# A change to a kernel

A Trainium2 kernel in raw Bass. Each change is traced through the code before it is run; then its result is given, and at the end why.

## The inputs

From the reference program:

~~~python
D_MODEL = 1024
BATCH = 1
SEQ = 512
DEPTH = 1
DEC_BATCH = 8
DEC_SEQ = 4
PAST_LEN = 1024
PAGE_SIZE = 128
HEAD_DIM = 64
FOX_HEADS = 8
DSW_HEADS = 8
FOX_W = FOX_HEADS * HEAD_DIM
DSW_W = DSW_HEADS * HEAD_DIM
DSW_WINDOWS = (128, 512, 2048)
DSW_DILATIONS = (1, 4, 16)
DSW_TAPS = DSW_WINDOWS[0] // DSW_DILATIONS[0] + 1
DSW_MAX_WINDOW = max(DSW_WINDOWS)
FFN_HIDDEN = ((8 * D_MODEL + 3 * 256 - 1) // (3 * 256)) * 256
Q_BLOCK = 128
ROPE_THETA = 10000.0
RMS_EPS = 1e-6
SCALE = HEAD_DIM ** -0.5
FORGET_BIAS_BASE = 2.0
IN_SIZES = (FOX_W, FOX_W, FOX_W, FOX_HEADS, DSW_W, DSW_W, DSW_W, D_MODEL, D_MODEL)
IN_COLS = sum(IN_SIZES)
kernel_name = "fox_dilated_window_hybrid_step"
_drawn_inputs = setup_inputs
def setup_inputs(seed: int = 0) -> dict:
    key = jax.random.key(seed)
    ks = iter(jax.random.split(key, 32))
    f32 = jnp.float32
    def nrm(shape, scale=1.0):
        return scale * jax.random.normal(next(ks), shape, f32)
    n_pages = PAST_LEN // PAGE_SIZE
    n_phys = (5 * DEC_BATCH * n_pages + 3) // 4
    win = min(DSW_MAX_WINDOW, PAST_LEN)
    inp = {}
    inp["x_prompt"] = nrm((BATCH, SEQ, D_MODEL))
    inp["x_sample"] = nrm((DEC_BATCH, DEC_SEQ, D_MODEL))
    inp["cache_k_fox"] = nrm((DEPTH, n_phys, PAGE_SIZE, FOX_HEADS, HEAD_DIM))
    inp["cache_v_fox"] = nrm((DEPTH, n_phys, PAGE_SIZE, FOX_HEADS, HEAD_DIM))
    inp["cache_logf_fox"] = jax.nn.log_sigmoid(
        FORGET_BIAS_BASE + 2.0 * jax.random.uniform(next(ks), (DEPTH, n_phys, PAGE_SIZE, FOX_HEADS), f32)
        + nrm((DEPTH, n_phys, PAGE_SIZE, FOX_HEADS), 0.5))
    inp["state_k_dsw"] = nrm((DEPTH, DEC_BATCH, win, DSW_HEADS, HEAD_DIM))
    inp["state_v_dsw"] = nrm((DEPTH, DEC_BATCH, win, DSW_HEADS, HEAD_DIM))
    inp["page_table"] = jax.random.permutation(next(ks), n_phys)[:DEC_BATCH * n_pages].reshape(
        DEC_BATCH, n_pages).astype(jnp.int32)
    inp["norm1_g"] = 1.0 + nrm((DEPTH, D_MODEL), 0.02)
    inp["w_in"] = nrm((DEPTH, D_MODEL, IN_COLS), D_MODEL ** -0.5)
    inp["b_f"] = FORGET_BIAS_BASE + 2.0 * jax.random.uniform(next(ks), (DEPTH, FOX_HEADS), f32)
    inp["q_norm_fox"] = 1.0 + nrm((DEPTH, HEAD_DIM), 0.02)
    inp["k_norm_fox"] = 1.0 + nrm((DEPTH, HEAD_DIM), 0.02)
    inp["q_norm_dsw"] = 1.0 + nrm((DEPTH, HEAD_DIM), 0.02)
    inp["k_norm_dsw"] = 1.0 + nrm((DEPTH, HEAD_DIM), 0.02)
    inp["w_o_fox"] = nrm((DEPTH, FOX_W, D_MODEL), FOX_W ** -0.5)
    inp["w_o_dsw"] = nrm((DEPTH, DSW_W, D_MODEL), DSW_W ** -0.5)
    inp["w_out"] = nrm((DEPTH, D_MODEL, D_MODEL), D_MODEL ** -0.5)
    inp["norm2_g"] = 1.0 + nrm((DEPTH, D_MODEL), 0.02)
    inp["w_gate"] = nrm((DEPTH, D_MODEL, FFN_HIDDEN), D_MODEL ** -0.5)
    inp["w_up"] = nrm((DEPTH, D_MODEL, FFN_HIDDEN), D_MODEL ** -0.5)
    inp["w_down"] = nrm((DEPTH, FFN_HIDDEN, D_MODEL), FFN_HIDDEN ** -0.5)
    return inp
def setup_inputs(seed=0):
    import zlib
    import numpy as np
    out = dict(_drawn_inputs(seed))
    spreads = {}
    factors = {'cache_logf_fox': 3.939,
     'norm1_g': 2.825,
     'q_norm_fox': 8.0,
     'k_norm_fox': 2.821,
     'q_norm_dsw': 8.0,
     'k_norm_dsw': 3.01,
     'norm2_g': 3.91}
    for name, (base, spread) in spreads.items():
        noise = np.random.default_rng([zlib.crc32(name.encode()), seed]).standard_normal(out[name].shape)
        drawn = base * np.exp(spread * noise) if base else spread * noise
        out[name] = __import__('jax').numpy.asarray(drawn.astype(out[name].dtype))
    for name, factor in factors.items():
        out[name] = (out[name] * factor).astype(out[name].dtype)
    return out
~~~

## The kernel

This version passes the check below. Parts that the changes do not touch are left out, as marked.

~~~python
import concourse.bass as bass
from concourse import mybir
from contextlib import ExitStack
D, TP, DB, DS = 1024, 512, 8, 4
TS = DB * DS
T = TP + TS
HALF = T // 2
KT = D // 128
HD, H = 64, 8
W = H * HD
NPAIR = W // 128
FFN, KF = 2816, 22
PAST, PAGE = 1024, 128
NPG = PAST // PAGE
# ... lines 15 to 18 left out
NDW = 5
NALL = NPG + NDW
NKF = 3
SF, SD = NPG * 128 + DS, DS + NDW * 128
# ... lines 23 to 25 left out
PASSES = ((0, 0), (0, 1), (1, 0))
COL_F, COL_G = 3 * W, 3 * W + H + 3 * W
BLOCKS = [W, 0, 3 * W + H + W, 3 * W + H, 2 * W, 3 * W + H + 2 * W]
# ... lines 29 to 35 stand in the diff
    ds = bass.ds
    ctx = ExitStack()
    with ctx:
        ctx.enter_context(nc.allow_non_contiguous_dma(reason="small parameter vectors"))
        names = set()
        def sem(name):
            return ctx.enter_context(nc.semaphore(name))
# ... lines 43 to 45 left out
        cur = [0]
# ... lines 47 to 51 left out
        def put(shape, at=None, part=128):
            n = 1
            for s in shape:
                n *= s
            if at is None:
                at = cur[0]
                cur[0] += n + -n % 8
            assert at + n <= ARENA, (at, n)
            count[0] += 1
            return shaped(nc.alloc_sbuf_tensor_at(f"buffer{count[0]}", [part, n], f32, offset=arena_at + 4 * at)[:, :], shape)
# ... lines 62 to 72 left out
        tri = cp[:, C_TRI:C_TRI + 128]
# ... lines 74 to 78 left out
        SEL = cur[0]
# ... lines 80 to 82 left out
        dswb = put([SD], SEL)
# ... lines 84 to 93 left out
        rstd = put([T])
# ... lines 95 to 99 left out
        GRat = cur[0]
        lfa = put([5, H])
        Ks = put([2, NPAIR, TS], cur[0])
        negcT = put([TP], part=8)
        Qs = put([2, DB, NPAIR, 2, DS])
        mx = put([4, 1])
        negm = put([4, 1])
        rs = put([4, 1])
# ... lines 108 to 113 stand in the diff
        X2f = put_r("x_split", [2 * KT * T + 96], X2at)
        X2 = X2f[:, 0:2 * KT * T].rearrange("p (a k n) -> p a k n", a=2, k=KT)
        Z = cur[0]
        rows = put([4, 5, W], Z)
        xrow = put([5, D], Z)
        WQ = put([2, 4, W], Z + 10240)
        sq = put([2, T], Z + 14336)
        sqx = put([D], Z + 14336)
        rt = put([2, W], Z + 15424)
# ... lines 123 to 132 left out
        qT = put([2 * NPAIR, T], Z + 16896)
        AT = put([2, NPAIR, T], Z + 16896)
        kT = put([2 * NPAIR, T], Z + 21248)
        negc = put([H, TP], Z + 12544)
        PP = [put([2, TP], Z + at) for at in (2048, 3072, 33024)]
        PTs = put([2, 2, TP], Z + 30976)
        K0 = put([NPG, W], Z + 12544)
        WR = put([4, 1024], Z)
        WS = put_r("w_split", [2, 2, 1024], Z + 4096)
        zg = put([16, T], Z + 8192)
        Vf = put([NPG, W], Z + 21248)
        Vd = put([NDW, W], Z + 25344)
        Vn = [put([W], Z + at) for at in (27904, 33640)]
        KTs = put([3, W], Z + 28416)
        Kr = put([NKF, W], Z + 29952)
        Kx = put([4, W], Z + 2048)
        S1 = put([SCOLS], Z + 31488)
        PT = put([NALL + 2, 32], Z + 33160)
        Ahl = put_r("a_split", [2, 2 * NPAIR, T], Z + 21248)
        M2 = put_r("m_split", [2, KT, T], Z + 8192)
        tg = put([2, T], Z + 29952)
        sq2 = put([2, T], Z + 31040)
        std2 = rstd
        tmpM = put([2, T], Z + 32128)
        Hhl = put_r("h_split", [2, KF, T], Z + 8192)
        sg = put([2, T], Z + 32128)
        tmpH = put([T], Z + 33216)
        gr = put([2, T], GRat)
        WSD = put_r("wd_split", [2, 2, KD * 128], Z)
# ... lines 162 to 180 stand in the diff
            return slice(at, at + 128)
        TO = (0, 1, 4, 2, 3)
        GP = 7
        HALF_STEPS = [0]
        for e in (2, 3, 3, 2, 3, 3, 2, 3, 3, 2, 3, 3):
            HALF_STEPS.append(HALF_STEPS[-1] + e)
        NST = 32
        def at_step(n):
            return n // 4, 3 - n % 4
# ... lines 190 to 200 left out
        kfs_v, vfs_v, kds_v, vds_v = [lay(a) for a in (kf_s, vf_s, kd_s, vd_s)]
        sk_v, sv_v = lay(state_k), lay(state_v)
        ck_v, cv_v = [a.rearrange("l n g h d -> (l n) g (h d)") for a in (cache_k, cache_v)]
# ... lines 204 to 214 left out
        xT_ps, xT_sb, xs_ps, xs_ok, xsh_ok = sem("xT_in_psum"), sem("xT_ready"), sem("xsT_in_psum"), sem("xsT_scaled"), sem("xs_hi")
        ss_ok, std_ok, rst_ok, dgx_ok, rb_ps, rb_ok, xn_ok = [sem("n1_" + s) for s in ("summed", "std", "rstd", "rstd_diag", "rstd_bc_psum", "rstd_bc", "xn_ready")]
        fT_ps, fT_ok, wfg_ok, pad_ok, zn_ok = sem("fT_in_psum"), sem("fT_copied"), sem("wf_scaled"), sem("eps_and_pads_laid"), sem("gate_normed")
        sq2_ok, sq2_used, std2_ok, rstd2_ok, u_ok = [sem("n2_" + s) for s in ("squared", "summed", "std", "rstd", "u_ready")]
        z_init = sem("zeroed")
# ... lines 220 to 222 left out
        xh_ok, uh_ok, ah_ok, al_ok = [sem(n) for n in ("xn_hi", "u_hi", "a_hi", "a_lo")]
        z_ps, z_used = sem("z_in_psum"), sem("z_copied")
        zs_ok, zs_sum, zs_std, zs_inv, row_s, row_ok = [sem("row_" + s) for s in ("squared", "summed", "std", "inverse", "step", "done")]
        tr_ps, tr_a, tr_v = sem("qkT_in_psum"), sem("qkT_copied_act"), sem("qkT_copied_dve")
        trs_ps, trs_ok = sem("sample_qkT_in_psum"), sem("sample_qkT_copied")
        st_k = sem("rows_stored")
        sts = sem("sample_rows_stored")
        cT_ps, cT_sb, nc_st, nc_in, st_v = sem("cT_in_psum"), sem("cT_ready"), sem("negc_rows_stored"), sem("negc_in"), sem("v_rows_stored")
        Qs_ok = sem("Qs_ready")
# ... lines 232 to 243 stand in the diff
        kt_ps, kt_a, kt_v = sem("skT_psum"), sem("skT_act"), sem("skT_dve")
        sc_ps, fm_ok, s1_ok, mx_ok, nm_ok, ef_ok, ed_ok, pT_ps, pT_a, pT_v, so_ps, ri_ok, on_ok, ot_ps, sat_ok = [sem("sa_" + n) for n in (
            "scores", "new_key_mask", "biased", "row_max", "row_negmax", "fox_probs", "dsw_probs", "probsT_psum", "probsT_act", "probsT_dve",
# ... lines 247 to 249 left out
        sg_ok, tg_ok, mt_ok, mh_ok, m_ok = sem("gates_sigmoid"), sem("merge_step"), sem("m_whole"), sem("m_hi"), sem("m_ready")
# ... lines 251 to 260 left out
        def _(sp):
            sp.dma_start(ident, cpack[:, C_ID:C_ID + 128]).then_inc(x_in[4], 16)
# ... lines 263 to 265 left out
            def shift(b):
                sp.dma_start(kds_v[b, 0:PAST - DS], sk_v[b, DS:PAST]).then_inc(cpy, 16)
                sp.dma_start(vds_v[b, 0:PAST - DS], sv_v[b, DS:PAST]).then_inc(cpy, 16)
            for n in range(12):
# ... lines 270 to 273 left out
                sp.dma_start(WQ[:, n % 2], win_v[:, 4 * kh:4 * kh + 4, BLOCKS[blk]:BLOCKS[blk] + W]).then_inc(wq_in[n % 2], 16)
                if n == 1:
                    sp.dma_start(cp[:, C_MEAN:C_END], cpack[:, C_MEAN:C_END]).then_inc(c_in, 16)
                    sp.dma_start(wf, win_v[:, :, COL_F:COL_F + H]).then_inc(c_in, 16)
# ... lines 278 to 283 stand in the diff
                        pg = sp.value_load(ptab[0:1, r:r + 1], min_val=0, max_val=n_phys - 1)
                        sp.dma_start(lfraw[r:r + 1], cl_v[ds(pg, 1)]).then_inc(l_in, 16)
                if n == 10:
# ... lines 287 to 289 left out
            sp.wait_ge(nc_st, 16)
            sp.wait_ge(wql_ok, 12)
            for h in (4, 6, 0, 2):
                if h == 0:
                    sp.wait_ge(z_ps, 5 * 11 + 3)
                sp.dma_start(negc[:, h:h + 2], negc_rows[h:h + 2].rearrange("(a h) t -> a h t", a=1).to_broadcast([128, 2, TP])).then_inc(nc_in, 16)
            ring = lambda s: WR[:, s].rearrange("p (k n) -> p k n", n=128)
            sp.wait_ge(tr_ps, 4)
            sp.wait_ge(st_k, 16 * 4)
            page0 = [sp.value_load(ptab[0:1, n:n + 1], min_val=0, max_val=n_phys - 1) for n in range(NPG)]
            for n in range(1, GP + 1):
# ... lines 301 to 312 stand in the diff
                return a[ds(r, 1)].rearrange("a g n -> (a g) n")
            def window(a, b, d):
# ... lines 315 to 366 stand in the diff
                elif m < 4:
# ... lines 368 to 373 stand in the diff
                if m == 4:
                    sp.wait_ge(sat_ok, 4 * DB)
                    for kh in range(2):
# ... lines 377 to 379 left out
            with sp.Fori(0, KF // 2) as i:
                for s in range(4):
                    sp.wait_ge(wl_ok, 32 + 4 * i + s - 3)
                    sp.dma_start(ring(s), wg_v[s % 2][:, :, ds((2 * i + s // 2) * 128, 128)]).then_inc(w_in_[s], 32)
# ... lines 384 to 387 left out
            sp.wait_ge(cpy, 16 * 2 * DB)
            sp.wait_ge(st_k, 16 * 4)
            sp.wait_ge(st_v, 16 * 2)
            sp.wait_ge(sts, 16 * 4)
        @block.gpsimd
        def _(pool):
            nc.gpsimd.memset(epsc, EPS).then_inc(pad_ok, 1)
            nc.gpsimd.memset(Qs, 0.0).then_inc(z_init, 1)
            nc.gpsimd.memset(lfx, 0.0).then_inc(z_init, 1)
            nc.gpsimd.memset(ssum, 1.0).then_inc(z_init, 1)
            nc.gpsimd.memset(lfall[:, NPG], 0.0).then_inc(z_init, 1)
            nc.gpsimd.memset(ssq, 1.0).then_inc(pad_ok, 1)
            nc.gpsimd.memset(X2f[:, 2 * KT * T:].bitcast(f32), 0.0).then_inc(pad_ok, 1)
            nc.gpsimd.memset(fT[0:8], 0.0).then_inc(pad_ok, 1)
            pool.wait_ge(wq_in[0], 16)
            for n, g in enumerate((kn_f, qn_f, kn_d, qn_d)):
                pool.dma_start(gains[:, n, :], g[0:1, :].to_broadcast([128, HD])).then_inc(p_in, 16)
            pool.dma_start(bf, b_f[0:1, :].to_broadcast([128, H])).then_inc(p_in, 16)
            pool.dma_start(ptab[0:1, :], page_table.rearrange("b n -> (b n)").rearrange("(a n) -> a n", a=1)).then_inc(p_in, 16)
            pool.dma_start(g2, norm2_g[0].rearrange("(k p) -> p k", p=128)).then_inc(p_in, 16)
            pool.wait_ge(p_in, 16 * N_PARAM)
            for r in range(SP_PAGES, DB * NPG):
                pg = pool.value_load(ptab[0:1, r:r + 1], min_val=0, max_val=n_phys - 1)
                pool.dma_start(lfraw[r:r + 1], cl_v[ds(pg, 1)]).then_inc(lg_in, 16)
            pool.wait_ge(lf_ok, 3)
            pool.dma_start(lf_p[0, 0].rearrange("(t p) h -> p t h", p=128), lfx[:, 0:4, :]).then_inc(sts, 16)
            pool.dma_start(lfs_v.rearrange("b s h -> (b s) h"), lfx[0:TS, 4, :]).then_inc(sts, 16)
            pool.wait_ge(sts, 32)
            pool.wait_ge(z_init, 4)
            pool.dma_start(lfall[0:DS, NPG], lfs_v.rearrange("b s h -> s b h")).then_inc(ln_in, 16)
            for blk, out_p, out_s in ((0, kfp_v, kfs_v), (2, kdp_v, kds_v)):
# ... lines 419 to 422 left out
                else:
                    pool.dma_start(out_s[:, PAST - DS:PAST, :], rows[0:TS, blk, 4, :]).then_inc(st_k, 16)
            for k, out_p, out_s in ((0, vfp_v, vfs_v), (1, vdp_v, vds_v)):
                pool.wait_ge(z_used, 5 * (4 + k) + 5)
                pool.dma_start(out_p, vrows[:, 0:4, k * W:(k + 1) * W]).then_inc(st_v, 16)
                if k == 0:
# ... lines 429 to 472 stand in the diff
                act.wait_ge(used, KT)
                for hf in range(2):
                    nc.scalar.activation(dst[:, hf * HALF:(hf + 1) * HALF], bank[6 + hf][:, 0:HALF], ACT.Sqrt, bias=epsc).then_inc(ok, 1)
            def hi(dst, src, whole, n, done):
                act.wait_ge(whole, n)
                nc.scalar.copy(dst, src).then_inc(done, 1)
            def wq_hi(n):
# ... lines 480 to 482 left out
                nc.scalar.copy(WQs[:, n % 2, 0], WQ[:, n % 2]).then_inc(wqh_ok, 1)
# ... lines 484 to 492 left out
            act.wait_ge(xs_ok, 1)
            nc.scalar.copy(X2[:, 0, :, TP:T], xgs).then_inc(xsh_ok, 1)
            def x_hi(k):
                act.wait_ge(xT_ps, k + 1)
                nc.scalar.activation(X2[:, 0, k, 0:TP], bank[k][:, :], ACT.Copy, scale=g1[:, k:k + 1]).then_inc(xh_ok, 1)
            def x_copy(k):
                act.wait_ge(xn_ok, k + 2)
                nc.scalar.copy(xT[:, k, 0:TP], bank[k][:, :]).then_inc(xT_sb, 1)
# ... lines 501 to 552 left out
            def logf_sums():
# ... lines 554 to 559 left out
                nc.scalar.copy(ncs[0:64, 512:1024], bank[7][0:64, :]).then_inc(cc_ok, 1)
                nc.scalar.copy(ncn[0:64], bank[6][0:64, 0:DS]).then_inc(cc_ok, 1)
                act.wait_ge(cc_ok, 3)
                act.dma_start(page_rows[:, 0:NPG * PAGE], ncs[0:64]).then_inc(ncs_st, 16)
                act.dma_start(page_rows[:, NPG * PAGE:SF], ncn[0:64]).then_inc(ncs_st, 16)
            def w_hi(c, s, first=False, gates=False):
                if isinstance(c, int) and c < 16 or gates:
                    act.wait_ge(w_in_[s], 16 * (c - s) + 32)
                else:
                    act.wait_ge(w_in_[s], 8 * (c - s) - 128 + (256 if s < 2 else 0) + 32)
                if not first:
                    act.wait_ge(prod_ps, 2 * c - 2)
                if first:
                    nc.scalar.copy(WS0[:, 0], W0).then_inc(wh_ok, 1)
                else:
                    nc.scalar.copy(WS[:, s % 2, 0], WR[:, s]).then_inc(wh_ok, 1)
            act.wait_ge(z_init, 3)
# ... lines 577 to 593 left out
            for u in range(0, 16, 2):
                blk, c = u // 4, u % 4
                dst = (kT, qT)[blk % 2][:, 4 * (blk // 2) + c]
                sc = 1.0 if blk % 2 == 0 else HD ** -0.5
                act.wait_ge(tr_ps, u + 1)
                nc.scalar.activation(dst[:, 0:TP], bank[u % 4][:, :], ACT.Copy, scale=sc).then_inc(tr_a, 1)
            def gate(n, hf, e):
                act.wait_ge(prod_ps, 2 * n + hf + 1)
                act.wait_ge(c_in, 32)
                nc.scalar.copy(zg[:, ds(n, 1), hf * HALF:(hf + 1) * HALF].rearrange("p a n -> p (a n)"),
                               bank[e][:, 0:HALF]).then_inc(g_ok, 1)
# ... lines 605 to 611 stand in the diff
                    gate_parts(n)
                    N = 128 * (at_step(n)[1] + 1)
                    if n == NST - 1 or half_at(n + 1) != half_at(n):
# ... lines 615 to 620 left out
                    if n in COPIES:
                        e, b = COPIES.index(n) % 2, 5 + COPIES.index(n) // 2
                        act.dma_start((kds_v, vds_v)[e][b, 0:PAST - DS], (sk_v, sv_v)[e][b, DS:PAST]).then_inc(cpy, 16)
                if 2 <= n < NST + 2:
# ... lines 625 to 627 left out
                    nc.scalar.copy(PTs[:, m % 2, 0, 0:N], bank[4][:, 0:N]).then_inc(pt_a, 1)
                if n >= 3:
# ... lines 630 to 632 left out
                    nc.scalar.copy(AT[:, p // 4, p % 4, i * 128:(i + 1) * 128], bank[6][:, i * 128:(i + 1) * 128]).then_inc(at_ok, 1)
# ... lines 634 to 640 left out
            act.wait_ge(st_v, 16 * 2)
            act.wait_ge(sts, 16 * 4)
            def keysT(b, ch):
                act.wait_ge(kt_ps, b * NALL + ch + 1)
                nc.scalar.copy(KTs[:, ch % 3], bank[ch % 2][:, :]).then_inc(kt_a, 1)
            def probs_of(b, k):
                act.wait_ge(nm_ok, 2 * b + k + 1)
                cols = S1[:, 0:SF] if k == 0 else S1[:, DNEW:SCOLS]
                nc.scalar.activation(cols, cols, ACT.Exp, bias=mneg[:, k:k + 1], accum_out=rsum[:, k:k + 1]).then_inc((ef_ok, ed_ok)[k], 1)
            def probs_T(b, f):
# ... lines 651 to 656 stand in the diff
                        if not last:
                            keysT(b + 1, ch)
# ... lines 659 to 665 left out
                keys_next(6, 8)
                w_hi(GP + 2 + b, 1 - s, gates=True)
# ... lines 668 to 673 stand in the diff
            for ch in range(0, NALL, 2):
                keysT(0, ch)
                if ch == 8:
                    w_hi(GP + 1, 0)
            gate(GP, 1, 2)
# ... lines 679 to 693 stand in the diff
                act.wait_ge(h_ok, m + 1)
                nc.scalar.activation(X2[:, 0, m], xT[:, m], ACT.Copy, scale=g2[:, m:m + 1]).then_inc(uh_ok, 1)
                if m >= 2:
                    act.wait_ge(sq2_used, m - 1)
                nc.scalar.activation(sq2[:, m % 2], xT[:, m], ACT.Square).then_inc(sq2_ok, 1)
            stds(sq2_used, std2_ok, std2)
            def d_hi(n):
# ... lines 701 to 708 left out
                nc.scalar.copy(WSD[:, s, 0], WDr[:, s].rearrange("p k n -> p (k n)")).then_inc(dh_ok, 1)
            def silu(m, s, first=False, last=False):
# ... lines 711 to 719 left out
                nc.scalar.copy(Hhl[:, 0, ds(m, 1)].rearrange("p a n -> p (a n)"), tmpH).then_inc(hh_ok, 1)
# ... lines 721 to 731 left out
            def yrows(m, s, warm):
# ... lines 733 to 736 left out
                nc.scalar.copy(yst[0:TS, s, 4, :], bank[5 + 2 * s][0:TS, 0:128]).then_inc(yst_ok, 1)
# ... lines 738 to 750 left out
        def _(dve):
            V = nc.vector
            def lo(dst, whole, part, done_hi, n, done):
                dve.wait_ge(done_hi, n)
                V.tensor_tensor(dst, whole, part.bitcast(f32), ALU.subtract).then_inc(done, 1)
# ... lines 756 to 801 left out
            def norm_block(blk, rope, i0):
# ... lines 803 to 812 left out
                for t in range(5):
# ... lines 814 to 827 left out
                    V.tensor_tensor(a, r, cosr[0:P, t:t + 1, :].to_broadcast([P, H, HD]), ALU.mult).then_inc(row_s, 1)
                    for e in range(2):
                        V.tensor_tensor(bb[:, :, 32 * e:32 * e + 32], r[:, :, 32 - 32 * e:64 - 32 * e],
                                        sinr[0:P, t:t + 1, 32 * e:32 * e + 32].to_broadcast([P, H, 32]), ALU.mult).then_inc(row_s, 1)
                    n = n + 3
                    dve.wait_ge(row_s, n)
                    V.tensor_tensor(r, a, bb, ALU.add).then_inc(row_ok, 1)
# ... lines 835 to 847 left out
            for u in range(1, 16, 2):
# ... lines 849 to 852 left out
                V.tensor_scalar(dst[:, 0:TP], bank[u % 4][:, :], sc, None, ALU.mult).then_inc(tr_v, 1)
                if c == 3:
                    dve.wait_ge(trs_ps, blk + 1)
                    V.tensor_scalar((kT, qT)[blk % 2][:, 4 * (blk // 2):4 * (blk // 2) + 4, TP:T],
                                    bank[4 + blk % 2][:, 0:4 * TS].rearrange("p (c n) -> p c n", n=TS), sc, None, ALU.mult).then_inc(trs_ok, 1)
            def w_lo(c, s):
                dve.wait_ge(wh_ok, c + 1)
                V.tensor_tensor(WS[:, s % 2, 1], WR[:, s], WS[:, s % 2, 0].bitcast(f32), ALU.subtract).then_inc(wl_ok, 1)
            pair = lambda a, n: a[:, 2 * (n % 2):2 * (n % 2) + 2].rearrange("p a b -> p (a b)")
            def step(n):
                if 1 <= n <= NST:
# ... lines 864 to 867 left out
                    N = 128 * (at_step(m)[1] + 1)
                    for j in range(2):
                        V.tensor_scalar(PP[m % 3][:, j, 0:N], PP[m % 3][:, j, 0:N], rinv[:, 2 * (m % 2) + j], None, ALU.mult).then_inc(pn_ok, 1)
                if n < NST:
# ... lines 872 to 878 stand in the diff
                        dve.wait_ge(pt_ps, 2 * (n - 3) + 2)
                    if p < 4:
                        dve.wait_ge(tri_ok, n + 1)
                    for j in range(2):
                        bias = negc[:, 2 * p + j, 0:N] if p < 4 else logc[:, (3 - i) * 128:512]
                        V.tensor_tensor_reduce(PP[n % 3][:, j, 0:N], bank[2 * (n % 2) + j][:, 0:N], bias,
                                               1.0, NEG, ALU.add, ALU.max, mx[:, 2 * (n % 2) + j]).then_inc(s_mx, 1)
                    dve.wait_ge(s_mx, 2 * n + 2)
                    V.tensor_scalar(pair(negm, n), pair(mx, n), -1.0, None, ALU.mult).then_inc(s_nm, 1)
# ... lines 888 to 898 left out
            dve.wait_ge(st_v, 16 * 2)
            dve.wait_ge(sts, 16 * 4)
            def keysT(b, ch):
                dve.wait_ge(kt_ps, b * NALL + ch + 1)
                V.tensor_copy(KTs[:, ch % 3], bank[ch % 2][:, :]).then_inc(kt_v, 1)
            def biased(cols, scores, bias, e):
                V.tensor_tensor_reduce(S1[:, cols], scores, bias, 1.0, NEG, ALU.add, ALU.max, mxs[:, e:e + 1]).then_inc(s1_ok, 1)
            def fox_bias(b, par, first=False):
# ... lines 907 to 910 left out
                V.tensor_tensor(new, new, fmask, ALU.add).then_inc(fm_ok, 1)
# ... lines 912 to 921 left out
            def row_max(b, k):
# ... lines 923 to 925 left out
                V.tensor_scalar(mneg[:, k:k + 1], mrow[:, k:k + 1], -1.0, None, ALU.mult).then_inc(nm_ok, 1)
# ... lines 927 to 931 left out
            def batch(b, s, last=False):
# ... lines 933 to 949 left out
                dve.wait_ge(so_ps, 2 * b + 2)
# ... lines 951 to 958 left out
                for k in range(2):
                    for j in range(2):
                        V.tensor_copy(AT[64 * j:64 * j + 64, k, :, ds(TP + b * DS, DS)], own(k, j)).then_inc(sat_ok, 1)
                if not last:
                    group(b + 1, 1 - s, 2)
                    row_max(b + 1, 0)
                keys_next(11)
                w_lo(GP + 2 + b, 1 - s)
# ... lines 967 to 973 stand in the diff
                if ch == 5:
                    group(0, 0, 0)
                if ch == 9:
                    w_lo(GP + 1, 0)
# ... lines 978 to 981 left out
            group(0, 0, 3)
            row_max(0, 1)
# ... lines 984 to 992 stand in the diff
                dve.wait_ge(sg_ok, m + 1)
                if m >= 1:
                    dve.wait_ge(mt_ok, m)
                for k in range(2):
                    for hf in range(2):
                        c = slice(hf * HALF, (hf + 1) * HALF)
                        V.tensor_tensor(tg[:, k, c], zg[:, m + 8 * k, c], bank[b0 + 2 * k + hf][:, 0:HALF], ALU.mult).then_inc(tg_ok, 1)
                w_lo(18 + m, (18 + m) % 4)
                dve.wait_ge(tg_ok, 4 * m + 4)
                V.tensor_tensor(tmpM[:, m % 2], tg[:, 0], tg[:, 1], ALU.add).then_inc(mt_ok, 1)
                lo(M2[:, 1, m], tmpM[:, m % 2], M2[:, 0, m], mh_ok, m + 1, m_ok)
            for m in range(8):
                b0 = 2 * (m % 2)
                if m < 6:
                    w_lo(26 + m, (26 + m) % 4)
# ... lines 1008 to 1013 stand in the diff
                i.then_inc(h_ok, 1)
                dve.wait_ge(uh_ok, m + 1)
                V.scalar_tensor_tensor(X2[:, 1, m], xT[:, m], g2[:, m:m + 1], X2[:, 0, m].bitcast(f32), ALU.mult, ALU.subtract).then_inc(u_ok, 1)
            w_lo(33, 1)
            w_lo(34, 2)
# ... lines 1019 to 1021 left out
            def hidden(m, s, first=False, last=False):
# ... lines 1023 to 1033 left out
                V.tensor_tensor(gr[:, s], gr[:, s], sg[:, s], ALU.mult).then_inc(gm_ok, 1)
# ... lines 1035 to 1041 left out
                V.tensor_tensor(tmpH, tmpH, gr[:, s], ALU.mult).then_inc(ht_ok, 1)
                dve.wait_ge(hh_ok, m + 1)
                V.tensor_tensor(Hhl[:, 1, ds(m, 1)].rearrange("p a n -> p (a n)"), tmpH,
                                Hhl[:, 0, ds(m, 1)].rearrange("p a n -> p (a n)").bitcast(f32), ALU.subtract).then_inc(hid_ok, 1)
# ... lines 1046 to 1069 left out
        def _(pe):
# ... lines 1071 to 1237 left out
            def values(n):
# ... lines 1239 to 1241 left out
                if n >= 1:
                    pe.wait_ge(at_ok, n)
# ... lines 1244 to 1249 left out
            for n in range(NST + 3):
# ... lines 1251 to 1253 left out
                else:
                    for m in range(8 * (n - NST), 8 * (n - NST) + 8):
                        if m == 0:
                            pe.wait_ge(wl_ok, GP + 1)
                            pe.wait_ge(g_ok, 2 * GP)
# ... lines 1259 to 1263 left out
            pe.wait_ge(at_ok, 32)
            pe.wait_ge(Qs_ok, 5)
            def keys_T(b, ch, first=False):
                if ch >= 2:
                    pe.wait_ge(kt_v if ch % 2 else kt_a, (6 if ch % 2 else 7) * b + ch // 2)
                elif not first:
                    pe.wait_ge(kt_v if ch else kt_a, (6 if ch else 7) * b)
                if first and ch < NPG:
# ... lines 1272 to 1279 stand in the diff
            def queries(k, b, c):
                return Qs[:, k, b, c].rearrange("p j q -> p (j q)")
            def scores(b, ch, first=False):
# ... lines 1283 to 1287 left out
                at = (32 + DS if ch == NPG else 128 * (ch - NPG - 1)) if ch >= NPG else 128 * (ch % 4)
# ... lines 1289 to 1297 left out
            def probs_T(b, f):
# ... lines 1299 to 1306 left out
                else:
                    nc.tensor.transpose(bank[5][:, 0:128], S1[:, key_cols(NALL - 1)], ident)
                    for k, at in enumerate((FNEW, DNEW)):
                        x = nc.tensor.transpose(bank[5][0:DS, 128 + 128 * k:256 + 128 * k], S1[:, at:at + DS], ident)
                x.then_inc(pT_ps, 1)
            def outputs(b, first):
                pe.wait_ge(pT_a, 2 * b + 2)
# ... lines 1314 to 1322 stand in the diff
                    n = (NPG, NDW)[k]
                    for ch in range(n):
                        for c in range(NPAIR):
                            x = mm(bank[6][32 * c:32 * c + 8, 128 * k:128 * k + 128], PT[:, ch + k * NPG, 8 * c:8 * c + 8],
                                   (Vf, Vd)[k][:, ch, 128 * c:128 * c + 128], start=False, stop=(ch == n - 1))
                    x.then_inc(so_ps, 1)
            def batch(b, s, first=False, last=False):
# ... lines 1330 to 1335 left out
                for ch in range(NALL):
                    if not last and ch + 2 < NALL:
                        keys_T(b + 1, ch + 2)
                    gates(g, s, 12 + 36 * ch // NALL, 12 + 36 * (ch + 1) // NALL)
                    if not last:
# ... lines 1341 to 1349 stand in the diff
                        x.then_inc(ot_ps, 1)
            keys_T(0, 0, True)
            keys_T(0, 1, True)
            for ch in range(NALL):
                if ch + 2 < NALL:
                    keys_T(0, ch + 2, True)
                for m in range(24 + 24 * ch // NALL, 24 + 24 * (ch + 1) // NALL):
# ... lines 1357 to 1360 left out
            pe.wait_ge(sat_ok, 4 * DB)
            pe.wait_ge(g_ok, 4 * DB)
            def merged(m, s, first):
# ... lines 1364 to 1366 left out
                for hf in range(2):
                    for k in range(2):
                        for n, (a, b) in enumerate(PASSES):
                            for e in range(NPAIR):
                                x = mm(bank[4 * s + 2 * k + hf][:, 0:HALF], WS[:, s, a, (4 * k + e) * 128:(4 * k + e + 1) * 128],
                                       Ahl[:, b, 4 * k + e, hf * HALF:(hf + 1) * HALF], start=(n == 0 and e == 0), stop=(n == 2 and e == NPAIR - 1))
                    x.then_inc(prod_ps, 1)
            def merged_first():
# ... lines 1375 to 1381 stand in the diff
                                       Ahl[:, b, 4 * k + e, hf * HALF:(hf + 1) * HALF], start=(n == 0 and e == 0), stop=(n == 2 and e == NPAIR - 1))
                x.then_inc(prod_ps, 2)
            merged_first()
# ... lines 1385 to 1492 left out
def kernel(**inputs):
# ... lines 1494 to 1497 left out
    arrays, args = {}, []
    cpack, dsw_rows = constants()
    for name, a in [(n, inputs[n]) for n in _INS] + [("cpack", cpack), ("dsw_rows", dsw_rows)]:
        a = np.ascontiguousarray(a)
        arrays["in_" + name] = a
# ... lines 1503 to 1508 stand in the diff
    for i, shape in enumerate(outs):
        args.append(nc.dram_tensor(f"out_{i}", shape, mybir.dt.float32, kind="ExternalOutput").ap())
    program(nc, *args)
    r = run_bass_kernel_spmd(nc, [arrays], core_ids=[0])
    return tuple(r.results[0][f"out_{i}"] for i in range(len(outs)))
~~~

## The check

Each version is built for the chip and then run in the instruction-level simulator with its race detector on. The run must end, and the outputs must be finite and agree with the reference within bounds. A version can fail by a data race, a semaphore race, a deadlock, NaN or inf, wrong values, a read of memory that it has not written, or a refusal by the build. The simulator fills memory that was never written with NaN and refuses most reads of bytes that still belong to an earlier tile.

## Change 1, to the kernel above

~~~diff
--- before.py
+++ after.py
@@ -29,7 +29,7 @@
 C_ID, C_MEAN, C_ONE, C_TRI, C_NTRI, C_LC, C_COS, C_SIN, C_FM = 0, 128, 256, 384, 512, 1408, 1920, 2240, 2560
 C_END = 2564
 def program(nc, x_prompt, x_sample, cache_k, cache_v, cache_lf, state_k, state_v, page_table, norm1_g, w_in, b_f,
-            qn_f, kn_f, qn_d, kn_d, w_o_fox, w_o_dsw, w_out, norm2_g, w_gate, w_up, w_down, cpack, dsw_rows, negc_rows, page_rows,
+            qn_f, kn_f, qn_d, kn_d, w_o_fox, w_o_dsw, w_out, norm2_g, w_gate, w_up, w_down, cpack, dsw_rows, negc_rows, page_rows, x_rows,
             y_p, y_s, kf_p, vf_p, lf_p, kd_p, vd_p, kf_s, vf_s, lf_s, kd_s, vd_s):
     f32, i32 = mybir.dt.float32, mybir.dt.int32
     ALU, ACT, AX = mybir.AluOpType, mybir.ActivationFunctionType, mybir.AxisListType
@@ -108,6 +108,7 @@
         rinv = put([4, 1])
         mrow, mneg, rsum, ri = [a[:, 0:2].rearrange("p a b -> p (a b)") for a in (mx, negm, rs, rinv)]
         mxs = ssq
+        Kt = put([NPG - NKF + 1, W], cur[0])
         xT = put([KT, T])
         X2at = cur[0]
         put([2 * KT * T + 96])
@@ -162,19 +163,14 @@
         yT = put([2, T], X2at)
         yst = put([2, 5, 128], X2at + 1088)
         bank = [ctx.enter_context(nc.psum_tensor(f"bank{i}", [128, 512], f32)) for i in range(8)]
-        Ke = put([NPG - NKF, W], Z + 12800 + W * NKF)
-        def in_ring(b, ch):
-            return ch < NKF or b > ch
-        def key_slot(b, ch):
-            if ch >= NPG:
-                return NKF + (ch - NPG) % 4
-            return ch % NKF if in_ring(b, ch) else NKF + 4 + ch - NKF
-        def key_rows(b, ch):
-            n = key_slot(b, ch)
-            return Kr[:, n, :] if n < NKF else Kx[:, n - NKF, :] if n < NKF + 4 else Ke[:, n - NKF - 4, :]
+        def key_rows(ch):
+            if ch < NKF:
+                return Kr[:, ch, :]
+            if ch < NPG:
+                return Kt[:, ch - NKF, :]
+            return Kx[:, ch - NPG, :] if ch < NALL - 1 else Kt[:, NPG - NKF, :]
         def loads_of(b, ch):
-            return sum(1 for e in range(b + 1) for c in range(NALL) if key_slot(e, c) == key_slot(b, ch)
-                       and (e < b or c <= ch) and (e > 0 or c >= NPG))
+            return b if ch < NPG else b + 1
         def key_cols(ch):
             d = ch - NPG
             at = 128 * ch if d < 0 else DNEW + DS if d == 0 else DNEW + DS + 128 * d
@@ -232,12 +228,13 @@
         s_ps, s_mx, s_nm, p_ok, pt_ps, pt_a, pt_v, o_ps, r_ok, pn_ok, at_ok, tri_ok = [sem("pa_" + s) for s in (
             "scores", "max_step", "negmax", "probs", "probsT_psum", "probsT_act", "probsT_dve", "out_psum", "recip",
             "probs_normed", "outT_ready", "diagonal_masked")]
-        vf_in, l_in, lg_in, ln_in, vd_in, vn_in = [sem(s) for s in ("vfox_in", "logf_pages_in", "logf_pages_in_pool", "logf_new_in", "vdsw_in", "vnew_in")]
-        ncs_st, dsw_in = sem("page_rows_stored"), sem("dsw_rows_in")
+        vf_in, l_in, lg_in, ln_in, vd_in = [sem(s) for s in ("vfox_in", "logf_pages_in", "logf_pages_in_pool", "logf_new_and_dsw_rows_in", "vdsw_in")]
+        ncs_st = sem("page_rows_stored")
         fb_in = [sem(f"fox_rows_in{e}") for e in range(2)]
         lt_ps, lp_ok = sem("logf_pages_T_psum"), sem("logf_page_sums")
         k0_in = sem("first_keys_in")
-        k_in = [sem(f"keys_in{s}") for s in range(NPG + 4)]
+        k_in = [sem(f"keys_in{s}") for s in range(NALL)]
+        x_moved = sem("x_stored_and_back")
         w_in_ = [sem(f"w_in{s}") for s in range(4)]
         wh_ok, wl_ok, prod_ps, g_ok = sem("w_hi"), sem("w_lo"), sem("product_halves"), sem("gate_copied")
         cc_ps, cc_ok = sem("sc_in_psum"), sem("sc_ready")
@@ -278,6 +275,9 @@
                 if n % 2 and n >= 3:
                     shift(blk - 1)
                 if n == 2:
+                    sp.wait_ge(xs_ok, 2)
+                    sp.wait_ge(xT_sb, KT)
+                    sp.dma_start(x_rows, xT.rearrange("p k n -> p (k n)")).then_inc(x_moved, 16)
                     sp.wait_ge(p_in, 16 * N_PARAM)
                 if 2 <= n < 8:
                     for r in range(4 * n - 8, 4 * n - 4):
@@ -301,12 +301,6 @@
                 if n >= 3:
                     sp.wait_ge(wl_ok, n - 1)
                 sp.dma_start(ring(n % 2), win_v[:, :, COL_G + n * 128:COL_G + (n + 1) * 128]).then_inc(w_in_[n % 2], 32)
-            sp.wait_ge(s_mx, 2 * 16)
-            for ch in range(NPG):
-                sp.dma_start(K0[:, ch], ck_v[ds(page0[ch], 1)].rearrange("a g n -> (a g) n")).then_inc(k0_in, 16)
-            sp.wait_ge(sts, 16 * 4)
-            sp.wait_ge(st_v, 16 * 2)
-            sp.wait_ge(at_ok, 32)
             def page_regs(b):
                 return [sp.value_load(ptab[0:1, b * NPG + n:b * NPG + n + 1], min_val=0, max_val=n_phys - 1) for n in range(NPG)]
             def page_of(a, r):
@@ -315,52 +309,56 @@
                 if d == 0:
                     return a[b, 0:512].rearrange("(g r) n -> g r n", r=16)[:, 0:4, :]
                 return a[b, 384 + 128 * d:512 + 128 * d]
-            def key(b, ch, src):
-                sp.dma_start(key_rows(b, ch), src).then_inc(k_in[key_slot(b, ch)], 16)
+            def key(b, ch, page):
+                src = page_of(ck_v, page[ch]) if ch < NPG else window(sk_v, b, ch - NPG)
+                sp.dma_start(key_rows(ch), src).then_inc(k_in[ch], 16)
             def all_values(b, page):
                 for n in range(NPG):
                     sp.dma_start(Vf[:, n, :], page_of(cv_v, page[n])).then_inc(vf_in, 16)
-                sp.dma_start(Vn[0][0:DS], vfs_v[b]).then_inc(vn_in, 16)
-                sp.dma_start(Vn[1][0:DS], vds_v[b, PAST - DS:PAST]).then_inc(vn_in, 16)
+                sp.dma_start(Vn[0][0:DS], vfs_v[b]).then_inc(vf_in, 16)
+                sp.dma_start(Vn[1][0:DS], vds_v[b, PAST - DS:PAST]).then_inc(vd_in, 16)
                 for d in range(NDW):
                     sp.dma_start(Vd[:, d, :], window(sv_v, b, d)).then_inc(vd_in, 16)
             def gate_weights(b):
                 sp.wait_ge(wl_ok, GP + b)
                 sp.dma_start(ring((GP + 1 + b) % 2), win_v[:, :, COL_G + (GP + 1 + b) * 128:COL_G + (GP + 2 + b) * 128]).then_inc(w_in_[(GP + 1 + b) % 2], 32)
+            sp.wait_ge(s_mx, 2 * 16)
+            for ch in range(NPG):
+                sp.dma_start(K0[:, ch], page_of(ck_v, page0[ch])).then_inc(k0_in, 16)
+            page = page_regs(1)
+            sp.wait_ge(x_moved, 16)
+            sp.wait_ge(fT_ps, 1)
+            key(0, NALL - 1, page0)
+            for ch in range(NKF, NPG):
+                key(1, ch, page)
+            sp.wait_ge(sts, 16 * 4)
+            sp.wait_ge(st_v, 16 * 2)
+            sp.wait_ge(at_ok, 32)
             for d in range(4):
-                key(0, NPG + d, window(sk_v, 0, d))
+                key(0, NPG + d, page0)
             gate_weights(0)
-            page = page_regs(1)
             for ch in range(NKF):
-                key(1, ch, page_of(ck_v, page[ch]))
-            for ch in range(NKF, NPG):
-                sp.wait_ge(kt_ps, min(NPG, ch + 2))
-                key(1, ch, page_of(ck_v, page[ch]))
-            sp.wait_ge(kt_ps, NPG + 1)
-            key(0, NPG + 4, window(sk_v, 0, 4))
+                key(1, ch, page)
             all_values(0, page0)
+            following = page_regs(2)
+            for ch in range(NPG, NALL):
+                sp.wait_ge(kt_ps, ch + 1)
+                key(1, ch, page)
             for b in range(1, DB):
-                for ch in range(NKF, NPG):
-                    if in_ring(b, ch):
-                        sp.wait_ge(kt_ps, NALL * b + ch - NKF + 1)
-                        key(b, ch, page_of(ck_v, page[ch]))
-                for d in range(4):
-                    sp.wait_ge(kt_ps, NALL * (b - 1) + NPG + (d if d else 4) + 1)
-                    key(b, NPG + d, window(sk_v, b, d))
                 gate_weights(b)
                 if b < DB - 1:
-                    following = page_regs(b + 1)
-                    last_user = [max(c for c in range(NPG) if c % NKF == s and in_ring(b, c)) for s in range(NKF)]
-                    firsts = [(last_user[s], s) for s in range(NKF)]
-                    others = [(ch, ch) for ch in range(NKF, NPG) if not in_ring(b + 1, ch)]
-                    for user, ch in sorted(firsts + others):
-                        sp.wait_ge(kt_ps, NALL * b + user + 1)
-                        key(b + 1, ch, page_of(ck_v, following[ch]))
-                sp.wait_ge(kt_ps, NALL * b + NPG + 1)
-                key(b, NPG + 4, window(sk_v, b, 4))
+                    for ch in range(NPG):
+                        sp.wait_ge(kt_ps, NALL * b + ch + 1)
+                        key(b + 1, ch, following)
                 sp.wait_ge(so_ps, 2 * b)
                 all_values(b, page)
-                page = following
+                if b < DB - 1:
+                    page = following
+                    if b < DB - 2:
+                        following = page_regs(b + 2)
+                    for ch in range(NPG, NALL):
+                        sp.wait_ge(kt_ps, NALL * b + ch + 1)
+                        key(b + 1, ch, page)
             for m in range(8):
                 if m < 2:
                     sp.wait_ge(wl_ok, 16 + m - 1)
@@ -368,6 +366,8 @@
                     sp.wait_ge(kt_ps, DB * NALL)
                 else:
                     sp.wait_ge(wl_ok, 16 + m - 3)
+                if m == 4:
+                    sp.dma_start(xT.rearrange("p k n -> p (k n)"), x_rows).then_inc(x_moved, 16)
                 for k in range(2):
                     sp.dma_start(ring(m % 4)[:, 4 * k:4 * k + 4], wof_v[k][:, :, m * 128:(m + 1) * 128]).then_inc(w_in_[m % 4], 16)
             for m in range(8):
@@ -429,44 +429,48 @@
                     pool.dma_start(out_s.rearrange("b s n -> (b s) n"), vrows[0:TS, 4, k * W:(k + 1) * W]).then_inc(sts, 16)
                 else:
                     pool.dma_start(out_s[:, PAST - DS:PAST, :], vrows[0:TS, 4, k * W:(k + 1) * W]).then_inc(sts, 16)
-            pool.wait_ge(tr_a, 8)
-            pool.wait_ge(tr_v, 8)
-            pool.wait_ge(trs_ok, 4)
-            pool.wait_ge(z_init, 3)
-            for k in range(2):
-                for j in range(2):
-                    nc.gpsimd.tensor_copy(Qs[64 * j:64 * j + 64, k, :, :, j, :],
-                                          qT[64 * j:64 * j + 64, 4 * k:4 * k + 4, TP:T].rearrange("p c (b q) -> p b c q", q=DS)).then_inc(Qs_ok, 1)
-            pool.wait_ge(Qs_ok, 4)
-            pool.wait_ge(nc_st, 16)
-            nc.gpsimd.tensor_copy(Ks.rearrange("p k c t -> p (k c) t"), kT[:, :, TP:T]).then_inc(Qs_ok, 1)
+            def sample_queries():
+                pool.wait_ge(tr_a, 8)
+                pool.wait_ge(tr_v, 8)
+                pool.wait_ge(trs_ok, 4)
+                pool.wait_ge(z_init, 3)
+                for k in range(2):
+                    for j in range(2):
+                        nc.gpsimd.tensor_copy(Qs[64 * j:64 * j + 64, k, :, :, j, :],
+                                              qT[64 * j:64 * j + 64, 4 * k:4 * k + 4, TP:T].rearrange("p c (b q) -> p b c q", q=DS)).then_inc(Qs_ok, 1)
+                pool.wait_ge(Qs_ok, 4)
+                pool.wait_ge(nc_st, 16)
+                nc.gpsimd.tensor_copy(Ks.rearrange("p k c t -> p (k c) t"), kT[:, :, TP:T]).then_inc(Qs_ok, 1)
             pool.wait_ge(c_in, 32)
             pool.wait_ge(nc_in, 16 * 4)
             for n in range(NST // 2):
-                if n < NST // 2:
-                    p, i = at_step(n)
-                    if n:
-                        pool.wait_ge(s_mx, 2 * n)
-                    blk = negc[:, 2 * p:2 * p + 2, 128 * i:128 * i + 128]
-                    nc.gpsimd.tensor_tensor(blk, blk, tri.rearrange("p (a n) -> p a n", a=1).to_broadcast([128, 2, 128]), ALU.add).then_inc(tri_ok, 1)
+                p, i = at_step(n)
+                if i < 3:
+                    pool.wait_ge(s_mx, 2 * n)
+                blk = negc[:, 2 * p:2 * p + 2, 128 * i:128 * i + 128]
+                nc.gpsimd.tensor_tensor(blk, blk, tri.rearrange("p (a n) -> p a n", a=1).to_broadcast([128, 2, 128]), ALU.add).then_inc(tri_ok, 1)
+                if n == 4:
+                    pool.wait_ge(tri_ok, 5)
+                    sample_queries()
+                    pool.wait_ge(Qs_ok, 5)
             pool.wait_ge(s_mx, 2 * NST)
             def fox_rows(b):
                 for h in range(H):
                     at = 32 * (h // 2) + 4 * (h % 2)
                     pool.dma_start(Fb[at:at + DS, b % 2], page_rows[b * H + h:b * H + h + 1].to_broadcast([DS, SF])).then_inc(fb_in[b % 2], 16)
             pool.wait_ge(ncs_st, 32)
-            pool.dma_start(dswb, dsw_rows).then_inc(dsw_in, 16)
+            pool.dma_start(dswb, dsw_rows).then_inc(ln_in, 16)
             nc.gpsimd.memset(Fb, 0.0).then_inc(z_init, 1)
             pool.wait_ge(z_init, 5)
             fox_rows(0)
             fox_rows(1)
             pool.wait_ge(rb_ok, 2)
             for n in range(16):
-                pool.wait_ge(g_ok, 2 * n + 2)
-                nc.gpsimd.tensor_tensor(zg[:, n, :], zg[:, n, :], rstd, ALU.mult).then_inc(zn_ok, 1)
                 if GP < n <= GP + DB - 2:
                     pool.wait_ge(nm_ok, 2 * (n - GP) - 1)
                     fox_rows(n - GP + 1)
+                pool.wait_ge(g_ok, 2 * n + 2)
+                nc.gpsimd.tensor_tensor(zg[:, n, :], zg[:, n, :], rstd, ALU.mult).then_inc(zn_ok, 1)
         @block.scalar
         def _(act):
             def stds(used, ok, dst):
@@ -605,7 +609,7 @@
             def gate_parts(t):
                 e = half_at(t)
                 for n in range(2, GP + 1):
-                    if t == HALF_STEPS[2 * n - 4] + 1:
+                    if t == HALF_STEPS[2 * n - 4] + 3:
                         w_hi(n, n % 2)
             def step(n):
                 if n < NST:
@@ -651,6 +655,10 @@
                 act.wait_ge(pT_ps, 4 * b + f + 1)
                 nc.scalar.copy(PT[:, 4 * f:4 * f + 4].rearrange("p e (c q) -> p e c q", q=8),
                                bank[5][:, :].rearrange("p (e c x) -> p e c x", e=4, x=32)[:, :, :, 0:8]).then_inc(pT_a, 1)
+            def out_hi(k0, k1):
+                act.wait_ge(so_ps, 2 * DB)
+                for k in range(k0, k1):
+                    nc.scalar.copy(Ahl[:, 0, k, 0:TP], AT[:, k // NPAIR, k % NPAIR, 0:TP]).then_inc(ah_ok, 1)
             def batch(b, s, last=False):
                 def keys_next(*chs):
                     for ch in chs:
@@ -668,6 +676,11 @@
                 keys_next(10)
                 if not last:
                     probs_of(b + 1, 0)
+                else:
+                    out_hi(0, 4)
+                    act.wait_ge(sat_ok, 4 * DB)
+                    nc.scalar.copy(Ahl[:, 0, :, TP:T].rearrange("p (a k) n -> p a k n", a=2), AT[:, :, :, TP:T]).then_inc(ah_ok, 1)
+                    out_hi(4, 8)
                 keys_next(12)
                 gate(GP + 1 + b, 1, 2)
             gate(GP, 0, 7)
@@ -679,15 +692,16 @@
             probs_of(0, 0)
             for b in range(DB):
                 batch(b, b % 2, last=b == DB - 1)
-            for k in range(2 * NPAIR):
-                hi(Ahl[:, 0, k], AT[:, k // NPAIR, k % NPAIR], sat_ok, 4 * DB, ah_ok)
-                if k == 5:
-                    w_hi(17, 1)
-            for m in range(8):
+            w_hi(17, 1)
+            def gates_sigmoid(m):
                 act.wait_ge(zn_ok, m + 9)
                 nc.scalar.activation(zg[:, m:m + 9:8, :], zg[:, m:m + 9:8, :], ACT.Sigmoid).then_inc(sg_ok, 1)
+            gates_sigmoid(0)
+            gates_sigmoid(1)
             for m in range(8):
                 w_hi(18 + m, (18 + m) % 4)
+                if m < 6:
+                    gates_sigmoid(m + 2)
                 hi(M2[:, 0, m], tmpM[:, m % 2], mt_ok, m + 1, mh_ok)
             for m in range(8):
                 w_hi(26 + m, (26 + m) % 4)
@@ -872,7 +886,7 @@
                     p, i = at_step(n)
                     N = 128 * (i + 1)
                     for g in range(2, GP + 1):
-                        if n == HALF_STEPS[2 * g - 4] + 1:
+                        if n == HALF_STEPS[2 * g - 4] + 3:
                             w_lo(g, g % 2)
                     dve.wait_ge(s_ps, n + 1)
                     if n >= 3:
@@ -967,7 +981,7 @@
                 if not last:
                     group(b + 1, 1 - s, 3)
                     row_max(b + 1, 1)
-            dve.wait_ge(dsw_in, 16)
+            dve.wait_ge(ln_in, 32)
             fox_bias(0, 0, first=True)
             for ch in range(1, NALL, 2):
                 keysT(0, ch)
@@ -984,9 +998,11 @@
             for b in range(DB):
                 batch(b, b % 2, last=b == DB - 1)
             for k in range(2 * NPAIR):
-                lo(Ahl[:, 1, k], AT[:, k // NPAIR, k % NPAIR], Ahl[:, 0, k], ah_ok, k + 1, al_ok)
-                if k == 6:
-                    w_lo(17, 1)
+                lo(Ahl[:, 1, k, 0:TP], AT[:, k // NPAIR, k % NPAIR, 0:TP], Ahl[:, 0, k, 0:TP], ah_ok, k + 1 if k < 4 else k + 2, al_ok)
+                if k == 3:
+                    lo(Ahl[:, 1, :, TP:T].rearrange("p (a k) n -> p a k n", a=2), AT[:, :, :, TP:T],
+                       Ahl[:, 0, :, TP:T].rearrange("p (a k) n -> p a k n", a=2), ah_ok, 5, al_ok)
+            w_lo(17, 1)
             for m in range(8):
                 c0, b0 = 16 + m, 4 * (m % 2)
                 dve.wait_ge(prod_ps, 2 * c0 + 2)
@@ -1008,6 +1024,7 @@
                 elif m == 7:
                     w_lo(32, 0)
                 dve.wait_ge(prod_ps, 2 * (24 + m) + 2)
+                dve.wait_ge(x_moved, 32)
                 for hf in range(2):
                     c = slice(hf * HALF, (hf + 1) * HALF)
                     i = V.tensor_tensor(xT[:, m, c], xT[:, m, c], bank[b0 + hf][:, 0:HALF], ALU.add)
@@ -1272,8 +1289,8 @@
                     pe.wait_ge(k0_in, 16 * NPG)
                     rows_ = K0[:, ch]
                 else:
-                    pe.wait_ge(k_in[key_slot(b, ch)], 16 * loads_of(b, ch))
-                    rows_ = key_rows(b, ch)
+                    pe.wait_ge(k_in[ch], 16 * loads_of(b, ch))
+                    rows_ = key_rows(ch)
                 for c in range(NPAIR):
                     x = nc.tensor.transpose(bank[ch % 2][:, c * 128:(c + 1) * 128], rows_[:, c * 128:(c + 1) * 128], ident)
                 x.then_inc(kt_ps, 1)
@@ -1314,9 +1331,8 @@
                 pe.wait_ge(pT_v, 2 * b + 2)
                 if not first:
                     pe.wait_ge(sat_ok, 4 * b)
-                pe.wait_ge(vn_in, 32 * b + 32)
                 for k in range(2):
-                    pe.wait_ge((vf_in, vd_in)[k], 16 * (NPG, NDW)[k] * (b + 1))
+                    pe.wait_ge((vf_in, vd_in)[k], 16 * ((NPG, NDW)[k] + 1) * (b + 1))
                     for c in range(NPAIR):
                         mm(bank[6][32 * c:32 * c + 8, 128 * k:128 * k + 128], PT[0:DS, NALL + k, 8 * c:8 * c + 8],
                            Vn[k][0:DS, 128 * c:128 * c + 128], start=True, stop=False)
@@ -1341,9 +1357,9 @@
                         scores(b + 1, ch)
                     if ch < 3:
                         probs_T(b, ch + 1)
-                    if ch == 5:
+                    if ch == (3 if last else 5):
                         outputs(b, first)
-                    if ch == 7:
+                    if ch == (5 if last else 7):
                         pe.wait_ge(on_ok, b + 1)
                         for k in range(2):
                             x = nc.tensor.transpose(bank[6][:, k * 128:(k + 1) * 128], onr[:, k, :], ident)
@@ -1375,7 +1391,7 @@
                 pe.wait_ge(wl_ok, 16 + 1)
                 for k in range(2):
                     for e in range(NPAIR):
-                        pe.wait_ge(al_ok, 4 * k + e + 1)
+                        pe.wait_ge(al_ok, 5 if k == 0 else 4 * k + e + 2)
                         for hf in range(2):
                             for n, (a, b) in enumerate(PASSES):
                                 x = mm(bank[2 * k + hf][:, 0:HALF], WS[:, 0, a, (4 * k + e) * 128:(4 * k + e + 1) * 128],
@@ -1503,6 +1519,7 @@
         args.append(nc.dram_tensor("in_" + name, a.shape, mybir.dt.from_np(a.dtype), kind="ExternalInput").ap())
     args.append(nc.dram_tensor("negc_rows", (H, TP), mybir.dt.float32, kind="Internal").ap())
     args.append(nc.dram_tensor("page_rows", (DB * H, SF), mybir.dt.float32, kind="Internal").ap())
+    args.append(nc.dram_tensor("x_rows", (128, KT * T), mybir.dt.float32, kind="Internal").ap())
     L = 1
     outs = [(1, TP, D), (DB, DS, D), (L, 1, TP, H, HD), (L, 1, TP, H, HD), (L, 1, TP, H), (L, 1, TP, H, HD), (L, 1, TP, H, HD),
             (L, DB, DS, H, HD), (L, DB, DS, H, HD), (L, DB, DS, H), (L, DB, PAST, H, HD), (L, DB, PAST, H, HD)]
~~~

### Trace

1. The hunks, in order.
- `x_rows`: new DRAM argument and Internal tensor (128, 4352).
- `Kt`: [6, 512] laid over `xT` at `cur[0]`.
- `Ke`, `key_slot` and `in_ring` go; `key_rows(ch)` is a fixed home per chunk; `loads_of` is b or b+1.
- Semaphores: `vn_in` and `dsw_in` go; `k_in` has 13; `x_moved` is new.
- SP: stores `xT` at n == 2, reorders key and value loads, reloads `xT` at m == 4.
- Pool: `sample_queries` moves to mask step 4; the `s_mx` wait stays only for i < 3; `dswb` counts on `ln_in`; `fox_rows` goes ahead of the `g_ok` wait.
- ACT/DVE: gate weight split at +3; `out_hi` in the last batch; `ah_ok` and `al_ok` have 9 counts; sigmoids interleave.
- DVE waits `x_moved` 32. PE: new `k_in`, `vf_in`, `vd_in` and `al_ok` thresholds; in the last batch outputs at ch 3, transposes at ch 5.

2. Space. `Kt` is 6·512 = 3072 floats, `xT` is 8·544 = 4352, and `put(..., cur[0])` does not advance. Nothing grows. Semaphores: minus 2, plus 1 key, plus 1 `x_moved`: no net change. `args` appends `x_rows` after `page_rows`, as the signature has it.

3. Is `xT` whole when stored? SP waits `xs_ok` 2 and `xT_sb` 8. `x_copy` gives `xT_sb` once per k for columns 0:512. The producer of the sample columns and the second `xs_ok` stand in lines left out; the name fits, and no printed line contradicts it. Whether ACT's copies need a weight load after n == 2 is likewise left out; the n = 2 load is issued before the wait.

4. May a key land in `Kt` while `xT` is still read? Before the first one SP passes `s_mx` 32, `x_moved` 16 and `fT_ps` 1. Sixteen finished score steps lie downstream of the norm and projections, and `x_moved` 16 ends the store's read. Between there and the merge no printed line reads `xT`. The reload at m == 4 follows the m = 2 and 3 wait `kt_ps, DB * NALL` (104), so every transpose from `Kt` has ended, and PE had waited for each key load. The first later reader waits `x_moved` 32; the two DMAs on that semaphore are separated by SP's own wait for 16. The Trainium skill's DMA page warns about two in flight on one semaphore; here they never are.

5. Key loads by hand. Batch 0 pages come from `K0`. Chunk 12 goes to `Kt[5]`, chunks 8..11 to `Kx`; PE waits 16·1. Batch 1 pages: `loads_of` = 1, first load, 16. Batch 1 chunk 8: SP waits `kt_ps` 9, then loads; PE waits 32. Batch 2 chunk 0: SP waits 13+0+1 = 14, the transpose of (1,0); PE waits 32. Batch 7 chunk 12: at b = 6 SP waits 78+12+1 = 91; PE waits 128. Each reload follows the transpose that had waited for the previous load, so neither overwrite nor shared count is loose.
`following` is regs(2) before the loop; at b = 1 it fills batch 2, then `page` becomes 2 and `following` 3; at b = 5 it becomes regs(7), used at b = 6. At b = 7 `page` is regs(7). Right.

6. Can SP's new order deadlock? `kt_ps` 9..13 come from the PE prologue, whose weights c = 7 and 8 are issued earlier (`gate_weights(0)`). c = 9, needed in batch 0, follows `kt_ps` 13 and `wl_ok` 8. The b = 1 page waits 14..21 belong to batch 0, whose values are already issued; `so_ps` 2 is its outputs. Batch 1 needs keys 2: pages loaded before `so_ps` 2, chunks 8..12 after `all_values(1)`, on waits 22..26 that batch 0 meets. At b = 7 `wl_ok` 14 is c = 13, long done. No cycle.

7. Values. Per batch `vf_in` gets 8+1 and `vd_in` 5+1 increments of 16; PE waits `16 * (n+1) * (b+1)`: 144 and 96 at b = 0, 1152 and 768 at b = 7. The next fill waits `so_ps` 2b, both outputs. Closed.

8. Pool mask steps. n = 0, 4, 8, 12 have i = 3, the first step of each pair p, so no earlier score step read that `negc` block. n = 5 (i = 2) still waits `s_mx` 10. The late query copy: `AT` lies on `qT`, and prompt steps write `AT` only at columns i·128 to i·128+127, at most 511; the copy reads 512:544. `kT` lies under `Vf`; does the Ks copy precede its fill? Pool waits `Qs_ok` 5 before mask 5, which gates DVE step 5, `at_ok` 32 and SP's `all_values(0)`. Its inputs `tr_a`, `tr_v`, `trs_ok` and `nc_st` precede the steps, so no cycle.

9. `ln_in`. Could the `dswb` load help satisfy the earlier wait for 16? `lfall` feeds the page rows, and Pool waits `ncs_st` 32 before issuing `dswb`. The exact `ln_in` 16 waiter is left out, but the sums need the landed data. DVE's 32 is then exact. `fox_rows(2)` waits `nm_ok` 1, so batch 0's use of that half of `Fb` is over; moving it ahead of `g_ok` 18 adds no dependency on a later gate.

10. Split at +3. `HALF_STEPS[2g-4]` for g = 2..7 is 0, 5, 10, 16, 21, 26, so steps 3, 8, 13, 19, 24, 29, all below 32. Gates 2..6 start at 5, 10, 16, 21, 26, at least two steps later; g = 7 is used only after the 32 score steps. `w_hi(2)` waits `prod_ps` 2, gate 0. PE's order inside a step is left out, but work of step g+2 is not needed for step g on the printed ACT and DVE waits.

11. `out_hi` space. `Ahl[:, 0]` covers Z+21248 to 25600: all of `Vf` and the first 256 columns of `Vd`. ACT waits `so_ps` 16, the end of both last outputs, which also implies `at_ok` 32 for `AT`. `Ahl[:, 1]` (to 29952) covers the rest of `Vd`, `Vn[0]` and `KTs`; DVE writes it after `ah_ok`, so after those reads. PE at ch 3 has issued probs 1..3 at ch 0..2, so `pT_a` and `pT_v` are met without `out_hi`. ACT's `sat_ok` 32 needs DVE after PE's ch 5 transpose; neither waits for ACT's later lines.

12. Counts. `ah_ok`: 4, sample 5, then 6..9. DVE waits 1..4, 5, 6..9. `al_ok` in the same order; PE waits 5 for k = 0 and 6..9 for k = 1. The sample operand has three free dimensions, 2·4·32, which the skill's three 3-D patterns for tensor-tensor hold.

13. Sigmoids. `M2` lies exactly on `zg`: `M2[:, 0, m]` on row m, `M2[:, 1, m]` on row 8+m. Does an early `M2` write spoil a later sigmoid? Iteration m writes rows m and m+8, sigmoid m+2 touches m+2 and m+10. DVE m needs `sg_ok` m+1, already issued two ahead; ACT's `hi` needs `mt_ok` m+1. `w_hi(18+m)` waits `prod_ps` 34+2m, product 16+m. No cycle.

14. No fault follows from the printed lines. The riskiest access is the key write into `xT`'s bytes; `sp.wait_ge(x_moved, 16)` with `s_mx` and `fT_ps` closes it on the way in, `kt_ps` 104 and `x_moved` 32 on the way out. What remains is in lines left out: the `xs_ok` total and early `xT` work. The forecast is a pass.

Verdict before the run: it passes the check (chance of passing: 83 in 100).

### Result

The version passed the check. It also gave the right result on a Trainium2 chip.

## Why change 1 passed

A near version failed with a data race:

~~~text
RaceCondition: Serialization hazard (Pool instruction with Q7 core 4 reading SBUF partitions 64-79 then Pool instruction with Q7 core 0 reading SBUF partitions 64-79): the earlier instruction is Pool instruction #76 and engine Pool is only synchronized with Pool instructions through #74 when the current instruction issues; two Q7 cores both reading, or both writing, the same 16 SBUF partitions at the same time can corrupt data and hang the Pool engine (seen on trn2 hardware). Make the Pool engine wait for the earlier instruction's completion before it issues the current one.
Earlier instruction:
[cut]
~~~

From that version to this one:

~~~diff
--- before.py
+++ after.py
@@ -451,5 +451,7 @@
                 nc.gpsimd.tensor_tensor(blk, blk, tri.rearrange("p (a n) -> p a n", a=1).to_broadcast([128, 2, 128]), ALU.add).then_inc(tri_ok, 1)
                 if n == 4:
+                    pool.wait_ge(tri_ok, 5)
                     sample_queries()
+                    pool.wait_ge(Qs_ok, 5)
             pool.wait_ge(s_mx, 2 * NST)
             def fox_rows(b):
~~~

The easiest place to break was the moved block `sample_queries()`, now run between mask steps 4 and 5 on Pool. Mask 4 starts at partition 0 over 128 partitions, so core 4 reads partitions 64-79. The copies with j = 1 read `qT[64 * j:64 * j + 64, ...]` from partition 64; cores are counted from the operand's start, so core 0 reads partitions 64-79. The bytes differ, the partitions are the same.

The near version's message names core 4 then core 0 on those partitions, with instruction #76 as the earlier one; it is likely mask 4: core 4 is on partitions 64-79 only when the operand starts at 0, and the masks are the last such instructions before the copies; the message as printed is cut before it names the instruction. `pool.wait_ge(tri_ok, 5)` makes Pool wait for five finished masks, mask 4 included. The rule is the message's; the GPSIMD page of the Trainium skill adds that consecutive Pool instructions are no barrier between cores.

In the kernel before the change the copies stood ahead of the mask loop, and `pool.wait_ge(Qs_ok, 4)` separated them from the `Ks` copy, which starts at 0 again.

The added `pool.wait_ge(Qs_ok, 5)` follows a copy and precedes mask 5, both starting at 0; whether it is needed for this hazard is not run. The rest holds by the waits in the trace, as far as the printed lines show them.

The trace in hindsight. The forecast was right, but the trace never tested Pool's cores against each other: step 8 looks only at `negc` bytes, `qT` columns and `kT` under `Vf`, and passes over `tri_ok` 5, the line that the near run turns on. Steps 4 and 5 decided the verdict. Steps 3 and 9 rested partly on left-out lines (the producers of `xs_ok`, the early `ln_in` waiter), and step 10 on the unseen gate schedule. The pass settles those doubts for the simulator, and the chip run gave the right result.

To carry over. When Pool compute instructions are moved beside others whose operands start at a different partition, map each one's cores from its own start and look for a completion wait between any two that put different cores on the same 16 partitions, even if both only read.
